# A change to a kernel

A Trainium2 kernel in Tile. Each change is traced through the code before it is run; then its result is given, and at the end why.

## The inputs

From the reference program:

~~~python
D_MODEL = 1024
BATCH = 1
SEQ = 512
DEPTH = 2
N_MIXERS = 2
NORM_EPS = 1e-6
D_RNN = 128 * round(4 * D_MODEL / (3 * 128))
LRU_BLOCKS = 16
LRU_BLOCK = D_RNN // LRU_BLOCKS
LRU_C = 8.0
CONV_WIDTH = 4
FOX_HEADS = 16
FOX_HEAD_DIM = D_MODEL // FOX_HEADS
QUERY_BLOCK = 128
PEER_HEADS = 8
PEER_KEYS = 128
PEER_EXPERTS = PEER_KEYS * PEER_KEYS
PEER_TOPK = 16
PEER_QDIM = 256
PEER_HALF = PEER_QDIM // 2
TOKEN_CHUNK = 128
kernel_name = 'hybrid_rglru_fox_peer_adaln'
~~~

The reference program's inputs, by name, type and shape:

~~~text
x: float32 [1, 512, 1024]
c: float32 [1, 1024]
l0_mix_norm_g: float32 [1024]
l0_mix_mod_w: float32 [1024, 3072]
l0_mix_mod_b: float32 [3072]
l0_lru_in_w: float32 [1024, 2816]
l0_lru_conv_w: float32 [4, 1408]
l0_lru_conv_b: float32 [1408]
l0_lru_ra_w: float32 [16, 88, 88]
l0_lru_ra_b: float32 [1408]
l0_lru_ri_w: float32 [16, 88, 88]
l0_lru_ri_b: float32 [1408]
l0_lru_lambda: float32 [1408]
l0_lru_out_w: float32 [1408, 1024]
l0_ffn_norm_g: float32 [1024]
l0_ffn_mod_w: float32 [1024, 3072]
l0_ffn_mod_b: float32 [3072]
l0_peer_q_w: float32 [1024, 2048]
l0_peer_subkey1: float32 [8, 128, 128]
l0_peer_subkey2: float32 [8, 128, 128]
l0_peer_u: float32 [16384, 1024]
l0_peer_v: float32 [16384, 1024]
l1_mix_norm_g: float32 [1024]
l1_mix_mod_w: float32 [1024, 3072]
l1_mix_mod_b: float32 [3072]
l1_fox_in_w: float32 [1024, 4112]
l1_fox_f_b: float32 [16]
l1_fox_q_norm_g: float32 [64]
l1_fox_k_norm_g: float32 [64]
l1_fox_out_w: float32 [1024, 1024]
l1_ffn_norm_g: float32 [1024]
l1_ffn_mod_w: float32 [1024, 3072]
l1_ffn_mod_b: float32 [3072]
l1_peer_q_w: float32 [1024, 2048]
l1_peer_subkey1: float32 [8, 128, 128]
l1_peer_subkey2: float32 [8, 128, 128]
l1_peer_u: float32 [16384, 1024]
l1_peer_v: float32 [16384, 1024]
~~~

## The kernel

This version passes the check below. Parts that the changes do not touch are left out, as marked.

~~~python
import itertools
import concourse.bass as bass
import concourse.tile as tile
from concourse import mybir
F32 = mybir.dt.float32
F32R = mybir.dt.float32r
BF = mybir.dt.bfloat16
F16 = mybir.dt.float16
I32 = mybir.dt.int32
U32 = mybir.dt.uint32
AF = mybir.ActivationFunctionType
OP = mybir.AluOpType
AX = mybir.AxisListType
PSUM = bass.MemoryType.PSUM
S = 512
D = 1024
TC = S // 128
KD = D // 128
DR = 1408
NR = DR // 128
EPS = 1e-6
FH = 16
FE = 64
NU = 2
LATE = 2
PH = 8
PK = 128
TOPK = 16
ROWN = [TOPK // (i + 1) for i in range(TOPK)]
ROWO = [sum(ROWN[:i]) for i in range(TOPK)]
NCAND = sum(ROWN)
NEG = -3.0e38
NFIRST = 68
XT = 32
EARLY = (4, 0, 0, 2, 0, 2, 2, 2)
NEARLY = sum(EARLY)
PUMP = (4.15, 1.35)
QROWS = 6
LAG = 2
AHEAD = 6
RX = 20
RS = 1.6
GP = ((54.4 + 1.3 * RX) * RS + 119.7 + 1.35 * (XT - RX)) / (NFIRST - 13)
GSCALE = 32768.0
M1 = 6
RING = 8
# ... lines 47 to 56 stand in the diff
def pool(tc, **kw):
    return tc.tile_pool(reuse_waits="tile", **kw)
def padded(pool, n, shape, dtype, **kw):
    size = 1
    for x in shape[1:]:
        size *= x
    t = pool.tile([shape[0], n + size], dtype, **kw)[:, n:]
    return t if len(shape) == 2 else t.rearrange("p (a b c) -> p a b c", b=shape[2], c=shape[3])
def bcast_rows(ap, n, length):
    return bass.AP(tensor=ap.tensor, offset=ap.offset, ap=[[0, n], [1, length]])
def setup(tc, ctx, g, x, c, out):
    nc = tc.nc
    g.tc, g.nc = tc, nc
    g.const = ctx.enter_context(pool(tc, name="const", bufs=1))
    g.hp = ctx.enter_context(pool(tc, name="hp", bufs=1))
    g.wraw = ctx.enter_context(pool(tc, name="wraw", bufs=2))
    g.wsp = ctx.enter_context(pool(tc, name="wsp", bufs=4))
    g.rows = ctx.enter_context(pool(tc, name="rows", bufs=1))
    g.small = ctx.enter_context(pool(tc, name="small", bufs=2))
    g.work = ctx.enter_context(pool(tc, name="work", bufs=2))
    g.dram = ctx.enter_context(pool(tc, name="dram", bufs=1, space=bass.MemoryType.DRAM))
    g.sc = g.const.tile([128, D], F32, name="sc")
    nc.sync.dma_start(g.sc, bcast_rows(c, 128, D))
    nc.scalar.activation(g.sc, g.sc, AF.Silu)
    xs = [g.dram.tile([S, D], F32, name=f"xs{i}") for i in range(3)]
    g.outs = [x[0], *xs, out[0]]
    g.xdram = x[0]
    ji = offsets(g, g.work)
    g.ident = g.const.tile([128, 128], F32, name="ident")
    nc.vector.tensor_scalar(g.ident, ji, 0.0, None, op0=OP.is_equal)
    g.identr = g.const.tile([128, 128], F32R, name="identr")
    nc.vector.tensor_copy(g.identr, g.ident)
    g.mhalf = g.const.tile([128, 1], F32, name="mhalf")
    nc.vector.memset(g.mhalf, -0.5)
    g.spare = g.const.tile([128, 48], F32, name="spare")
    g.order = range(TC)
    g.nw = None
def offsets(g, pool):
    ji = pool.tile([128, 128], I32, name="ji", tag="ji", bufs=1)
    g.nc.gpsimd.iota(ji, pattern=[[1, 128]], base=0, channel_multiplier=-1)
    return ji
def load_x(g, queue):
    for _ in x_loads(g, queue):
        pass
    g.nguard = pool(g.tc, name="nw", bufs=TC, side="right")
    g.nw = g.nguard.__enter__()
    g.rown = {}
def x_loads(g, queue):
    g.xguard = pool(g.tc, name="xp", bufs=1, side="right")
    xp = g.xguard.__enter__()
    g.X = []
    g.xnext = g.outs.pop(0)
    for t in range(TC):
        xt = xp.tile([128, D], F32, name=f"x{t}")
        queue.dma_start(xt, g.xdram[t * 128:(t + 1) * 128, :])
        g.X.append(xt)
        yield
def store_x(g, t, half=None):
    ds = slice(0, D) if half is None else slice(half * 512, half * 512 + 512)
    g.tc.keep_in_program_order(g.nc.scalar.dma_start(g.xnext[t * 128:(t + 1) * 128, ds], g.X[t][:, ds]))
def drop_x(g):
    if g.nw:
        g.nguard.__exit__(None, None, None)
        g.nw = None
    g.xguard.__exit__(None, None, None)
    g.xdram = g.xnext
class Stream:
    def __init__(self, g, items, ahead=3):
        self.g, self.ahead = g, ahead
        self.blocks = [(i, b) for i in items for b in range(i[2])]
        self.raw, self.parts = None, []
        self.n = self.loads = 0
        self.third = None
        self.on_pool = False
        self.next = None
        self.spare = None
        self.hold = None
        self.pin = lambda x: x
        self.folded = None
    def fetch(self):
        (src, shape, n), b = next(x for x in self.blocks[len(self.parts):] if x[1] == 0)
        self.loads += 1
        raw, bufs = self.g.wraw, 2
        if self.third and self.loads % 3 == 0:
            raw, bufs = self.third[self.loads // 3 % len(self.third)], 1
        self.next = raw.tile([128, n, *shape], F32, name="wraw", tag="wraw", bufs=bufs)
        self.g.nc.sync.dma_start(self.next, src)
    def fill(self, last):
        g, nc = self.g, self.g.nc
        last = min(last, len(self.blocks) - 1)
        while len(self.parts) <= last:
            (src, shape, n), b = self.blocks[len(self.parts)]
            if b == 0:
                if self.next is None:
                    self.fetch()
                self.raw, self.next = self.next, None
            raw = self.raw[:, b]
            sp = self.spare or g.wsp
            hi = sp.tile([128, *shape], F32R, name="whi", tag="whi")
            if src is self.folded:
                self.pin(nc.scalar.activation(hi, raw, AF.Copy))
                c = slice(32, 32 + FH)
                self.pin(nc.vector.tensor_sub(hi[:, :, c], raw[:, :, c], hi[:, :, :FH]))
                self.parts.append((hi,))
                continue
            lo = sp.tile([128, *shape], F32R, name="wlo", tag="wlo")
            self.pin(nc.scalar.activation(hi, raw, AF.Copy))
            if self.hold is None:
                self.pin((nc.gpsimd if self.on_pool else nc.vector).tensor_sub(lo, raw, hi))
            else:
                self.hold.append((lo, raw, hi))
            self.parts.append((hi, lo))
# ... lines 169 to 177 left out
def mod_gen(g, pool, mwT, sub, rows, bufs=2, pin=True, queue=None, ring=None, unit=1.2):
# ... lines 179 to 186 left out
    for k, r in enumerate(rows):
# ... lines 188 to 192 left out
        if KD <= r < 2 * KD:
            nc.vector.tensor_scalar(dot, dot, sub.b[:, r:r + 1], 1.0, op0=OP.add, op1=OP.add)
# ... lines 195 to 197 left out
        if k + bufs < len(rows):
            got.append(load(rows[k + bufs]))
        yield unit
def mod_pool(g, pool, mwT, sub, rows, bufs):
    nc = g.nc
    V, A, P = nc.vector, nc.scalar, nc.gpsimd
    pin = g.tc.keep_in_program_order
    if any(KD <= r < 2 * KD for r in rows):
        bg = pool.tile([128, KD], F32, name="mbg", tag="mbg", bufs=1)
        V.scalar_tensor_tensor(bg, sub.b[:, KD:2 * KD], 1.0, sub.g, op0=OP.add, op1=OP.mult)
    def summed(r, wf):
        dot = pool.tile([128, 1], F32, name="qdot", tag="qdot", bufs=4)
        pin(A.activation(wf, wf, AF.Copy, accum_out=dot))
# ... lines 211 to 221 left out
    for k, r in enumerate(rows):
        wf = got.pop(0)
        pin(P.tensor_tensor(wf, wf, g.sc, op=OP.mult))
        late.append((r, wf))
        if len(late) > LAG:
            summed(*late.pop(0))
        if k + bufs - LAG < len(rows):
            got.append(load(rows[k + bufs - LAG]))
# ... lines 230 to 237 left out
    line = g.dram.tile([KD, 128], F32, name="line", tag="line", bufs=2)
    ps = psum.tile([128, S], F32, name="pacc", tag="acc")
# ... lines 240 to 244 left out
def natural(g, psum, h, tokens, out, half, tag="tp", bufs=1):
    ps = psum.tile([128, 4, 128], F32, name="nat", tag=tag, bufs=bufs)
    for k in range(4):
        for i, part in enumerate(h):
# ... lines 249 to 251 left out
def split(g, hi, lo, raw, eng=None):
    g.nc.scalar.activation(hi, raw, AF.Copy)
    (eng or g.nc.vector).tensor_sub(lo, raw, hi)
def norm_first(g, mwT, sub):
    tc, nc = g.tc, g.nc
    V, A, T = nc.vector, nc.scalar, nc.tensor
# ... lines 258 to 262 left out
    with pool(tc, name="mw0", bufs=10) as mw, pool(tc, name="nw", bufs=2) as nw, \
# ... lines 264 to 287 left out
        V.scalar_tensor_tensor(bg, sub.b[:, KD:2 * KD], 1.0, sub.g, op0=OP.add, op1=OP.mult)
# ... lines 289 to 308 left out
        for t in g.order:
# ... lines 310 to 312 left out
            if t < 2:
                columns.append(dot((0, KD + 1)[t]))
        columns.pop(0)()
        w, ps, hold = [], [], []
        def high(b):
            g.stream.spare, g.stream.hold, g.stream.pin = nw if b < 2 else None, hold, pin
            w.append(g.stream.take(0))
            g.stream.spare, g.stream.hold, g.stream.pin = None, None, lambda x: x
        def products(s):
            for b in range(min(s + 1, m)):
                if s == b:
                    ps.append(g.lps.tile([128, S], F32, name="pacc", tag="acc"))
# ... lines 325 to 333 left out
        for k in range(KD):
# ... lines 335 to 339 left out
            if k + 1 < KD:
                if k:
                    columns.append(dot(KD + k + 1))
                columns.append(dot(k + 1))
# ... lines 344 to 355 left out
def normed_rows(g, nw, t, bufs=3):
    nc = g.nc
    V, A = nc.vector, nc.scalar
    X = g.X[t]
    xn = nw.tile([128, D], F32, name="xn", tag="xn", bufs=bufs)
    ss = nw.tile([128, 2], F32, name="ss", tag="ss")
    half = [slice(i * D // 2, (i + 1) * D // 2) for i in range(2)]
    for i in range(2):
        A.activation(xn[:, half[i]], X[:, half[i]], AF.Square, scale=D ** -0.5, accum_out=ss[:, i:i + 1])
    ms = nw.tile([128, 1], F32, name="ms", tag="ms")
    V.tensor_scalar(ms, ss[:, 0:1], ss[:, 1:2], EPS, op0=OP.add, op1=OP.add)
# ... lines 367 to 371 left out
def squares(g, t, i):
    if t not in g.rown:
        g.rown[t] = [g.nw.tile([128, n], F32, name=name, tag=name)
                     for n, name in ((D, "xn"), (2, "ss"), (1, "ms"), (1, "rs"))]
    xn, ss = g.rown[t][:2]
    half = slice(i * D // 2, (i + 1) * D // 2)
    g.tc.keep_in_program_order(g.nc.scalar.activation(xn[:, half], g.X[t][:, half], AF.Square, scale=D ** -0.5,
                                                      accum_out=ss[:, i:i + 1]))
def root(g, t):
    _, ss, ms, rs = g.rown[t]
    pin = g.tc.keep_in_program_order
    pin(g.nc.vector.tensor_scalar(ms, ss[:, 0:1], ss[:, 1:2], EPS, op0=OP.add, op1=OP.add))
# ... lines 384 to 389 left out
def norm(g, cols, ffn):
    tc, nc = g.tc, g.nc
    V, A, T = nc.vector, nc.scalar, nc.tensor
# ... lines 393 to 395 left out
    with pool(tc, name="hw", bufs=2) as nw, pool(tc, name="nps1", bufs=1, space=PSUM) as psum:
# ... lines 397 to 412 left out
        with pool(tc, name="nps0", bufs=1, space=PSUM) as psum0:
# ... lines 414 to 420 left out
            for i in range(int(ffn), 2):
                squares(g, last, i)
            root(g, last)
# ... lines 424 to 443 left out
def proj_early(g, psum, h, m, n=S, between=None):
# ... lines 445 to 447 left out
    ps = [psum.tile([128, S], F32, name="pacc", tag="acc")[:, :n] for _ in range(m)]
# ... lines 449 to 457 left out
def proj_t(g, psum, h, n=S, bank=None, pin=lambda x: x):
    nc = g.nc
    whi, wlo = g.stream.take()
    hhi, hlo = h
    ps = (psum.tile([128, S], F32, name="pacc", tag="acc") if bank is None else bank)[:, :n]
# ... lines 463 to 475 left out
def out_plan(src, nk):
    plan = []
    for half in range(2):
        k = 0
        while k < nk:
            n = 2 if k + 4 <= nk else 1
            m = min(2, nk - k)
            plan.append((src[half][:, k:k + n * m, :], (m, 512), n))
            k += n * m
    return plan
def out_proj(g, psum, y, nk, grow, bg, third):
    T = g.nc.tensor
    yhi, ylo = y
    load_x(g, g.nc.gpsimd)
    for half in range(2):
# ... lines 491 to 493 left out
        held = 2 + half
# ... lines 495 to 509 left out
        for t in range(TC):
# ... lines 511 to 515 left out
            if not half:
                squares(g, t, 0)
                bg.pump(1.2)
            elif t < TC - 1:
                if t:
                    scaled(g, t - 1)
                squares(g, t, 1)
                root(g, t)
# ... lines 524 to 531 left out
    def tile(self, *a, **k):
        self.n += 1
        return self.pools[(self.n - 1) % len(self.pools)].tile(*a, **k)
# ... lines 535 to 559 left out
def lru(g, h, head, conv, bias, lam, during, grow_fn, after):
    tc, nc = g.tc, g.nc
    V, A = nc.vector, nc.scalar
    with pool(tc, name="lruy", bufs=1) as ly:
# ... lines 564 to 566 left out
        with pool(tc, name="lru", bufs=1) as lp, pool(tc, name="lruw", bufs=2) as lw:
# ... lines 568 to 581 left out
            V.tensor_scalar(den, th, 3.0, None, op0=OP.add)
            V.reciprocal(den, den)
            V.tensor_scalar(u, th, -1.0, 1.0, op0=OP.mult, op1=OP.add)
# ... lines 585 to 594 left out
            with pool(tc, name="lps2", bufs=2, space=PSUM) as psum2:
# ... lines 596 to 599 left out
                def gates(chunks):
                    sg, T, m = {}, {}, {}
                    for o in chunks:
                        gh, gl = g.stream.take()
                        ins = [i for i in (o - 1, o, o + 1) if 0 <= i < NR]
                        for w in range(2):
# ... lines 606 to 611 left out
                            sg[o, w] = lw.tile([128, S], F32, name=f"sg{w}", tag=f"sg{w}")
                            A.activation(sg[o, w], ps, AF.Tanh, scale=0.5, bias=gb[:, w, o:o + 1])
                    for o in chunks:
                        r = sg[o, 0]
# ... lines 616 to 618 left out
                    for o in chunks:
                        m[o] = lw.tile([128, S], F32, name="m", tag="m")
                        tc.keep_in_program_order(A.activation(m[o], T[o], AF.Sqrt, scale=0.25))
                    for o in chunks:
                        a, i_ = sg[o, 0], sg[o, 1]
                        V.scalar_tensor_tensor(m[o], a, 1.0, m[o], op0=OP.add, op1=OP.mult)
                        V.scalar_tensor_tensor(i_, i_, 1.0, xc[o], op0=OP.add, op1=OP.mult)
                        V.tensor_mul(m[o], m[o], i_)
                        hs = T[o]
                        V.tensor_tensor_scan(hs, a, m[o], 0.0, op0=OP.mult, op1=OP.add)
                        V.tensor_mul(hs, hs, ge[o])
                        split(g, yhi[:, o, :], ylo[:, o, :], hs)
                for j in range(NR):
# ... lines 632 to 637 left out
                    for k in (2, 1, 0):
                        V.scalar_tensor_tensor(xc[j], xp[:, k:k + S], cv[:, j, k:k + 1], xc[j],
                                               op0=OP.mult, op1=OP.add)
                    xh[j] = lw.tile([128, S], F32R, name="xh", tag="xh", bufs=4)
                    xl[j] = lw.tile([128, S], F32R, name="xl", tag="xl", bufs=4)
                    split(g, xh[j], xl[j], xc[j])
# ... lines 644 to 657 left out
def finish_mixer(g, y, nk, grow, after):
    with pool(g.tc, name="ysp", bufs=1) as yp, pool(g.tc, name="mw", bufs=2) as mw, \
# ... lines 660 to 663 left out
        for k in range(nk):
            split(g, yhi[:, k, :], ylo[:, k, :], y[:, k, :])
        out_proj(g, psum, (yhi, ylo), nk, grow, Background(*after(mw)), mw)
def atanh2(g, out, u, u2):
    V = g.nc.vector
    V.tensor_mul(u2, u, u)
    n = 8
    V.tensor_scalar(out, u2, 2.0 / (2 * n + 1), 2.0 / (2 * n - 1), op0=OP.mult, op1=OP.add)
    for k in range(n - 2, -1, -1):
        V.tensor_mul(out, out, u2)
        V.tensor_scalar(out, out, 2.0 / (2 * k + 1), None, op0=OP.add)
# ... lines 675 to 687 left out
def peer_plan(q_w, sk, uT, v):
# ... lines 689 to 696 left out
    for k in range(-AHEAD // 2, PK // 2):
        if k >= 0:
            plan.append(down[k])
        if k + AHEAD // 2 < PK // 2 and not stored(k + AHEAD // 2):
            plan.append(up[k + AHEAD // 2])
    return plan
def peer(g, norm_fn, u, v, grow_fn, query_rows, nq, last_rows, nd, cost):
    tc, nc = g.tc, g.nc
    V, A, T = nc.vector, nc.scalar, nc.tensor
# ... lines 706 to 711 left out
    with pool(tc, name="pk", bufs=1) as pk:
# ... lines 713 to 724 left out
        def first_up(psum, c, ps=None):
            ps = proj_t(g, psum, h, NX) if ps is None else ps
            at = pa.tile([128, NX], F32, name="at", tag="at", bufs=4)
# ... lines 728 to 731 left out
        for i, c in enumerate(ups_after(0)):
            if i == 2:
                done.append(proj_t(g, None, h, NX, bank))
# ... lines 735 to 762 left out
        def search(hd):
# ... lines 764 to 767 left out
            for i in range(8):
                n = ROWN[i]
                V.tensor_tensor(cand[:, :, ROWO[i]:ROWO[i] + n], v2[:, :, 0:n],
                                v1[:, :, i:i + 1].to_broadcast([128, TC, n]), op=OP.add)
            V.tensor_tensor(cand[:, :, ROWO[8]:NCAND], v1[:, :, 8:16],
                            v2[:, :, 0:1].to_broadcast([128, TC, 8]), op=OP.add)
            for t in range(TC):
                top16(top[:, t, hd, :], pos[:, t, hd, :], cand[:, t, :], NCAND)
        def queries(pw, psum, banks):
# ... lines 777 to 780 left out
            def scores(hd, w, qh, ql, skh, skl):
# ... lines 782 to 787 left out
                turned.append((hd, w, sc))
# ... lines 789 to 800 left out
            for hd in range(PH):
                for w in range(2):
# ... lines 803 to 812 left out
                    todo.append([hd, w, qh, ql])
# ... lines 814 to 833 left out
        def fold(x, n, last):
            while n > 2:
                V.tensor_tensor(x[:, 0:n // 2, :], x[:, 0:n:2, :], x[:, 1:n:2, :], op=OP.add)
                n //= 2
            a, b = (x[:, i, :].rearrange("p (h k) -> p h k", h=PH) for i in range(2))
            V.tensor_tensor(last, a, b, op=OP.add)
        def route_half(t, q):
            if q == 0:
# ... lines 842 to 848 left out
                for w, src in enumerate((d1, idxs[1][:, t])):
# ... lines 850 to 852 left out
                    env["tab"].append(x)
# ... lines 854 to 880 left out
        def weights():
# ... lines 882 to 885 left out
            V.tensor_reduce(gs, ex, axis=AX.X, op=OP.add)
            V.reciprocal(gs, gs)
        def route(t):
# ... lines 889 to 895 left out
            e.append(gt.rearrange("p a b -> p (a b)"))
            if t >= nd - 1:
                ei = (pk if t >= nd else rt).tile([128, 128], I32, name="ei", tag="ei" if t >= nd else "back")
                V.scalar_tensor_tensor(ei, e[0], float(PK), e[1], op0=OP.mult, op1=OP.add)
                e.append(ei)
            yield RS * 1.1
        def looked_up(t, pu, pw, psum):
# ... lines 903 to 912 left out
            def fetch(j):
# ... lines 914 to 926 left out
                rows.append(r)
# ... lines 928 to 958 left out
            V.reciprocal(inv[own], most[own])
# ... lines 960 to 981 left out
        def dense_gates(t, pu, pw, psum, todo):
# ... lines 983 to 989 left out
            for i, s in enumerate((e1, e2, gt)):
# ... lines 991 to 1021 left out
            for b in range(8):
# ... lines 1023 to 1039 left out
                todo.append((t * 8 + b, p2, pg))
            if t == nd - 1:
                products(*todo.pop())
        def gathered(t, out):
# ... lines 1044 to 1047 left out
                rows = env["gat"].tile([128, D], F32, name="rows", tag="gat")
# ... lines 1049 to 1058 left out
            for j in range(128):
# ... lines 1060 to 1062 left out
                if j + RING < 128:
                    ahead.append(fetch(u, j + RING))
# ... lines 1065 to 1067 left out
            for j in range(128):
# ... lines 1069 to 1074 left out
                else:
                    i = V.scalar_tensor_tensor(acc, r, w, acc, op0=OP.mult, op1=OP.add)
                tc.keep_in_program_order(i)
                yield 1.2
            out.append(acc)
# ... lines 1080 to 1092 left out
        for t in range(nd, TC):
            rest.append([])
            late.append(gathered(t, rest[-1]))
# ... lines 1096 to 1119 left out
        with pool(tc, name="vw", bufs=2) as vw, pool(tc, name="vps", bufs=2, space=PSUM) as psum:
# ... lines 1121 to 1197 left out
            for t in range(TC - 1, -1, -1):
# ... lines 1199 to 1204 left out
                for d in range(2):
# ... lines 1206 to 1209 left out
                    add = add_gated(g, t, ds, acc[t][d] if t < nd else rest[t - nd][0][:, ds], env["grow"])
                    if t:
                        add()
                        if g.outs:
                            squares(g, t, d)
                    else:
                        late.append(add)
                for d, add in enumerate(late):
                    add()
# ... lines 1219 to 1223 left out
                elif t:
                    if t < TC - 1:
                        scaled(g, t + 1)
                    root(g, t)
# ... lines 1228 to 1230 left out
def log_sigmoid(g, lp, z, n):
    V, A = g.nc.vector, g.nc.scalar
    a, b, c, d = (lp.tile([n, S], F32, name=f"ls{i}", tag=f"ls{i}") for i in range(4))
    A.activation(a, z, AF.Abs)
    A.activation(a, a, AF.Tanh, scale=0.5)
    V.tensor_scalar(b, a, 3.0, None, op0=OP.add)
    V.reciprocal(b, b)
    V.tensor_scalar(a, a, -1.0, 1.0, op0=OP.mult, op1=OP.add)
    V.tensor_mul(a, a, b)
    atanh2(g, c, a, b)
    V.tensor_scalar(d, z, 0.0, None, op0=OP.min)
# ... lines 1242 to 1249 left out
def fox(g, norm_fn, fb, qg, kg, during, grow_fn, after):
    tc, nc = g.tc, g.nc
    V, A, T = nc.vector, nc.scalar, nc.tensor
    cx = g.dram.tile([FH, 2, 4, S], F32R, name="cx")
    with pool(tc, name="foxy", bufs=1) as fy:
# ... lines 1255 to 1258 left out
        with pool(tc, name="fox", bufs=1) as fp:
# ... lines 1260 to 1262 left out
            def values(half, own, psum, ws, between=None):
                acc = {t: psum.tile([128, 512], F32, name="vacc", tag="vacc", bufs=2) for t in own}
                for i in range(KD // 2):
                    if len(ws) == i:
                        ws.append(g.stream.take(0))
# ... lines 1268 to 1280 left out
            for _ in steps:
                pass
            qgc = fp.tile([128, 1], F32, name="qgc")
            nc.sync.dma_start(qgc, qg)
            kgc = fp.tile([128, 1], F32, name="kgc")
            nc.sync.dma_start(kgc, kg)
            V.tensor_scalar(qgc, qgc, FE ** -0.5, None, op0=OP.mult)
            fbc = fp.tile([FH, 1], F32, name="fbc")
            nc.sync.dma_start(fbc, fb)
            sel = fp.tile([128, 128 + NU * 4 - 2], F32, name="sel")
            V.memset(sel, 0.0)
            for hd in range(2):
                r = NU * 4 - 2 + hd
                V.memset(sel[hd * 64:hd * 64 + 64, r:r + 1], 1.0)
            def chosen(i, u):
                r = NU * 4 - 2 - u * 4 - i * 2
                return sel[:, r:r + 128]
            selT = fp.tile([128, 2, NU, 128], F32R, name="selT")
            mask = fp.tile([128, 128], F32, name="mask")
            V.tensor_scalar(mask, offsets(g, g.work), 0.5, -1.0e30, op0=OP.is_gt, op1=OP.mult)
            with pool(tc, name="foxf", bufs=1) as ff, \
                    pool(tc, name="fps0", bufs=1, space=PSUM) as psum:
                values(0, order[2:], psum, ws)
                ps = psum.tile([128, S], F32, name="pacc", tag="acc")
                wf, = g.stream.take()
                for k in range(KD):
                    for x in h:
                        T.matmul(ps, wf[:, k, :], x[:, k, :], start=(k == 0 and x is hhi), stop=(k == KD - 1 and x is hlo))
                z = ff.tile([FH, S], F32, name="z")
                A.activation(z, ps[32:32 + FH], AF.Copy)
                V.scalar_tensor_tensor(z, ps[:FH], fbc, z, op0=OP.add, op1=OP.add)
                lf = log_sigmoid(g, ff, z, FH)
                one = ff.tile([FH, S], F32, name="one")
                V.tensor_tensor(one, z, z, op=OP.is_equal)
                cum = ff.tile([FH, S], F32, name="cum")
                V.tensor_tensor_scan(cum, one, lf, 0.0, op0=OP.mult, op1=OP.add)
                oner = ff.tile([FH, S], F32R, name="oner")
                V.tensor_copy(oner, one)
                ch = ff.tile([FH, S], F32R, name="ch")
                cl = ff.tile([FH, S], F32R, name="cl")
                split(g, ch, cl, cum)
                nch = ff.tile([FH, S], F32R, name="nch")
                ncl = ff.tile([FH, S], F32R, name="ncl")
                V.tensor_scalar(nch, ch, -1.0, None, op0=OP.mult)
                V.tensor_scalar(ncl, cl, -1.0, None, op0=OP.mult)
                for side, rows in enumerate(((oner, oner, ch, cl), (nch, ncl, oner, oner))):
                    for i, r in enumerate(rows):
                        tc.keep_in_program_order(nc.gpsimd.dma_start(cx[:, side, i, :], r))
                for i in range(2):
                    for u in range(NU):
                        ps = psum.tile([128, 128], F32, name="selps", tag="selps", bufs=2)
                        T.transpose(ps, chosen(i, u), g.ident)
                        A.activation(selT[:, i, u, :], ps, AF.Copy)
                ws = []
                values(1, order[:2], eps, ws)
                values(1, order[2:], psum, ws)
            eguard.__exit__(None, None, None)
            with pool(tc, name="foxw", bufs=2) as fw, \
                    pool(tc, name="fps", bufs=2, space=PSUM) as psum:
                pin = tc.keep_in_program_order
                n = S // NU
                stacks, pending = {}, []
                count = {"chunk": 0, "slot": 0}
                def product(*a, **k):
                    pin(T.matmul(*a, **k))
                def soon(chunks, act, slot=0):
                    pending.append((count["chunk"] + chunks, slot, act))
                def proj(done):
                    whi, wlo = g.stream.take()
                    ps = psum.tile([128, S], F32, name="pacc", tag="acc")
                    for k in range(KD):
                        product(ps, whi[:, k, :], hhi[:, k, :], start=(k == 0), stop=False)
                        product(ps, whi[:, k, :], hlo[:, k, :], start=False, stop=False)
                        product(ps, wlo[:, k, :], hhi[:, k, :], start=False, stop=(k == KD - 1))
                        if k == KD - 1:
                            done(ps)
                        yield
                def early_gate(j):
                    def done(ps):
                        A.activation(y[:, j, :], ps, AF.Tanh, scale=0.5)
                    return proj(done)
                def late_gate(j):
                    def done(ps):
                        sg = fw.tile([128, S], F32, name="sg", tag="sq", bufs=1)
                        A.activation(sg, ps, AF.Tanh, scale=0.5)
                        soon(0, lambda: V.scalar_tensor_tensor(y[:, j, :], sg, 1.0, y[:, j, :], op0=OP.add, op1=OP.mult),
                             (j + 1) * 8 + LAGP + LAGS)
                    return proj(done)
                def pair(j, lag):
                    ss = psum.tile([128, n], F32, name="ssq", tag="n", bufs=1)
                    raw, root = [], []
                    def evicted(i, gc):
                        def done(ps):
                            sq = fw.tile([128, S], F32, name="sq", tag="sq", bufs=1)
                            A.activation(sq, ps, AF.Square)
                            raw.append(fw.tile([128, S], F32, name="raw", tag=f"raw{i}"))
                            A.activation(raw[i], ps, AF.Copy, scale=gc)
                            soon(SQL, lambda: squares(i, sq))
                        return done
                    def squares(i, sq):
                        for u in range(NU):
                            product(ss, chosen(i, u), sq[:, u * n:(u + 1) * n], start=(i == 0 and u == 0),
                                    stop=(i == 1 and u == NU - 1))
                        if i == 1:
                            V.tensor_scalar(ss, ss, 1.0 / FE, EPS, op0=OP.mult, op1=OP.add)
                            V.reciprocal(ss, ss)
                            A.activation(ss, ss, AF.Sqrt)
                            root.extend(fw.tile([128, n], F32R, name=x, tag=x, bufs=1) for x in ("rh", "rl"))
                            split(g, *root, ss)
                            soon(lag, lambda: scaled_by(0))
                            soon(lag + 2, lambda: scaled_by(1))
                            soon(lag + 2, lambda: stacked(j, raw), (j - 1) * 8)
                    def scaled_by(i):
                        b = psum.tile([128, S], F32, name="rsb", tag="n", bufs=1)
                        for u in range(NU):
                            us = slice(u * n, (u + 1) * n)
                            product(b[:, us], selT[:, i, u, :], root[0], start=True, stop=False)
                            product(b[:, us], selT[:, i, u, :], root[1], start=False, stop=True)
                        V.tensor_mul(raw[i], raw[i], b)
                    for i, gc in enumerate((qgc, kgc)):
                        yield from proj(evicted(i, gc))
                def stacked(j, raw):
                    qn, kn = raw
                    stacks[j] = []
                    for par in range(2):
                        own = slice(par * 64, par * 64 + 64)
                        oth = slice(64 - par * 64, 128 - par * 64)
                        hd = j * 2 + par
                        qs = fw.tile([128, S], F32R, name="qs", tag="qs", bufs=4)
                        qx = fw.tile([68, S], F32R, name="qx", tag="qx", bufs=4)
                        A.activation(qs[own], qn[own], AF.Copy)
                        V.tensor_sub(qs[oth], qn[own], qs[own])
                        A.activation(qx[0:64], qn[own], AF.Copy)
                        nc.gpsimd.dma_start(qx[64:68], cx[hd, 0])
                        stacks[j].append([qs, qx])
                    for par in range(2):
                        own = slice(par * 64, par * 64 + 64)
                        oth = slice(64 - par * 64, 128 - par * 64)
                        hd = j * 2 + par
                        ks = fw.tile([128, S], F32R, name="ks", tag="ks", bufs=4)
                        kx = fw.tile([68, S], F32R, name="kx", tag="kx", bufs=4)
                        A.activation(ks[own], kn[own], AF.Copy)
                        A.activation(ks[oth], kn[own], AF.Copy)
                        V.tensor_sub(kx[0:64], kn[own], ks[own])
                        nc.gpsimd.dma_start(kx[64:68], cx[hd, 1])
                        stacks[j][par] += [ks, kx]
                def fillers():
                    yield from pair(0, 12)
                    for j in range(LATE):
                        yield from early_gate(j)
                    yield from pair(1, LAGR)
                    for j in range(2, KD):
                        yield from pair(j, LAGR)
                    for j in range(LATE, KD):
                        yield from late_gate(j)
                bg = Background(*during(fw))
                fill = fillers()
                live = [True]
                def due(every=False):
                    k = 0
                    while k < len(pending):
                        c, slot, act = pending[k]
                        if count["slot"] >= slot and (every or count["chunk"] >= c):
                            pending.pop(k)
                            act()
                        else:
                            k += 1
                def step(m=1):
                    for _ in range(m):
                        if live[0]:
                            live[0] = next(fill, 0) is None
                        count["chunk"] += 1
                        due()
                class Head:
                    pass
                def scores(x, qb):
                    if qb == 0:
                        if x.par == 0:
                            x.vs = fw.tile([128, TC, 4, 64], F32R, name="vs", tag="vs")
                            x.vj = vt[:, :, x.j * 128:(x.j + 1) * 128]
                            split(g, x.vs[:, :, 0:4:3, :], x.vs[:, :, 1:3, :], x.vj.rearrange("p t (a b) -> p t a b", b=64))
                        x.pt = []
                    m = (qb + 1) * 128
                    qsl = slice(qb * 128, m)
                    qs, qx, ks, kx = stacks[x.j][x.par]
                    sc = psum.tile([128, S], F32, name="s", tag="s")
                    product(sc[:, :m], qs[:, qsl], ks[:, :m], start=True, stop=False)
                    product(sc[:, :m], qx[:, qsl], kx[:, :m], start=False, stop=True)
                    V.tensor_add(sc[:, qsl], sc[:, qsl], mask)
                    nm = fw.tile([128, 1], F32, name="nm", tag="nm", bufs=4)
                    V.tensor_reduce(nm, sc[:, :m], axis=AX.X, op=OP.max, negate=True)
                    p = fw.tile([128, S], F32, name="p", tag="p", bufs=LAGP + 2)
                    l = fw.tile([128, 1], F32, name="l", tag="l", bufs=4)
                    A.activation(p[:, :m], sc[:, :m], AF.Exp, bias=nm, accum_out=l)
                    V.reciprocal(l, l)
                    V.tensor_scalar(p[:, :m], p[:, :m], l, None, op0=OP.mult)
                    return p
                def turned(x, qb, p):
                    tp = psum.tile([128, TC, 128], F32, name="tp", tag="tp")
                    for kb in range(qb + 1):
                        pin(T.transpose(tp[:, kb, :], p[:, kb * 128:kb * 128 + 128], g.ident))
                    half = qb // 2
                    if qb == 2 * half:
                        x.pt.append([fw.tile([128, qb + 2, 256], F32R, name=f"{t}{half}", tag=f"{t}{half}", bufs=1)
                                     for t in ("pth", "ptl")])
                    pth, ptl = x.pt[half]
                    hsl = slice(qb % 2 * 128, qb % 2 * 128 + 128)
                    split(g, pth[:, :qb + 1, hsl], ptl[:, :qb + 1, hsl], tp[:, :qb + 1, :])
                def summed(x, half):
                    if half == 0:
                        x.o = psum.tile([128, S], F32, name="o", tag="o", bufs=1)
                    nk = 2 * half + 2
                    for kb in range(nk):
                        first = max(0, kb - 2 * half) * 128
                        v = x.vs[:, kb, 2 * x.par:2 * x.par + 2, :].rearrange("p a b -> p (a b)")
                        for w in x.pt[half]:
                            product(x.o[:, half * 256 + first:half * 256 + 256], v, w[:, kb, first:],
                                    start=(kb == 0 and w is x.pt[half][0]), stop=(kb == nk - 1 and w is x.pt[half][1]))
                    if half == 0:
                        return
                    own = slice(x.par * 64, x.par * 64 + 64)
                    oth = slice(64 - x.par * 64, 128 - x.par * 64)
                    yj = y[own, x.j, :].rearrange("p (a b) -> p a b", b=128)
                    to = x.vj[own] if x.j < LATE else yj
                    parts = [x.o[w].rearrange("p (a b) -> p a b", b=128) for w in (own, oth)]
                    A.activation(to, parts[1], AF.Copy)
                    V.tensor_tensor(to, parts[0], to, op=OP.add)
                    if x.j < LATE:
                        V.scalar_tensor_tensor(yj, yj, 1.0, to, op0=OP.add, op1=OP.mult)
                step(4 * KD + LATE * KD)
                heads, before = [], []
                pace = 0.0
                slots = 8 * KD
                while True:
                    i = count["slot"]
                    hd, qb = divmod(i, TC)
                    now = None
                    if i < slots:
                        x = Head()
                        x.j, x.par = divmod(hd, 2)
                        if qb == 0:
                            if x.par:
                                x.vs, x.vj = heads[-1].vs, heads[-1].vj
                            heads.append(x)
                        x = heads[-1]
                        now = (x, qb, scores(x, qb))
                    elif not pending and not live[0]:
                        break
                    pace += PACE
                    m = int(pace)
                    pace -= m
                    step(m - m // 2)
                    before.append(now)
                    was = before.pop(0) if len(before) > LAGP else None
                    if was:
                        turned(*was)
                    step(m // 2)
                    at = (i - LAGP - LAGS) % TC, (i - LAGP - LAGS) // TC
                    if at[0] in (1, 3) and 0 <= at[1] < 2 * KD:
                        summed(heads[at[1]], at[0] // 2)
                    count["slot"] += 1
                    due()
                    if i % 6 == 2:
                        bg.pump(1.2)
                    if i == slots - 8:
                        grow = grow_fn(psum)
                bg.finish()
        finish_mixer(g, y, KD, grow, after)
def model(tc, *aps):
    from contextlib import ExitStack
    a = dict(zip(NAMES, aps))
    g = Ctx()
    subs = ("l0_mix", "l0_ffn", "l1_mix", "l1_ffn")
    with ExitStack() as ctx:
        setup(tc, ctx, g, a["x"], a["c"], a["out"])
# ... lines 1556 to 1599 left out
def layouts(inp):
# ... lines 1601 to 1624 left out
    for w, name in enumerate(("l0_lru_ra_w", "l0_lru_ri_w")):
# ... lines 1626 to 1665 left out
def kernel(**inputs):
# ... lines 1667 to 1671 left out
    aps = [nc.dram_tensor(k, v.shape, mybir.dt.from_np(v.dtype), kind="ExternalInput").ap() for k, v in arrays.items()]
    aps.append(nc.dram_tensor("out_0_dram", (1, S, D), F32, kind="ExternalOutput").ap())
# ... lines 1674 to 1677 left out
~~~

## The check

Each version is built for the chip and then run in the instruction-level simulator with its race detector on. The run must end, and the outputs must be finite and agree with the reference within bounds. A version can fail by a data race, a semaphore race, a deadlock, NaN or inf, wrong values, a read of memory that it has not written, or a refusal by the build. The simulator fills memory that was never written with NaN and refuses most reads of bytes that still belong to an earlier tile. Tile gives a tile its slot at its first write; tiles of one tag take their slots in the order in which the code first writes them, while other ready work may be reordered; a deadlock over slots is found when the kernel is built.

## Change 1, to the kernel above

~~~diff
--- before.py
+++ after.py
@@ -47,10 +47,10 @@
 MB = 2
 LP = 1.55
 AT = 4
-LAGR = 5
+LAGR = 8
 LAGP = 2
-LAGS = 1
-SQL = 4
+LAGS = 2
+SQL = 5
 PACE = 2.15
 class Ctx:
     pass
~~~

### Trace

1. The diff has one hunk of three constants.
   - LAGR goes from 5 to 8. It is the delay passed to `pair(j, LAGR)` for j ≥ 1, and governs `scaled_by` (PSUM tag "n", bufs=1) and `stacked`.
   - LAGS goes from 1 to 2. It governs the slot at which `summed` runs (tags pth0/ptl0/pth1/ptl1, o) and the gate threshold.
   - SQL goes from 4 to 5. It governs when `squares` runs (tag sq, PSUM tag "n").
   - No shape or operand changes.

2. Clock. `step` does `next(fill, 0)`, then `count["chunk"] += 1`, then `due()`. A projection yields 8 times, so a pair starting at chunk s calls its q `done` while the count is s+7 and its k `done` at s+15. The fillers are pair 0 at 0, two early gates at 16 to 31, pair 1 at 32, pair 2 at 48, pair 3 at 64, back to back up to pair 7 at 128.

3. SQL and tag sq (bufs=1). `sq` is written at s+7 and read by `squares` at s+12; the next write is at s+15. In `late_gate`, `sg` shares the tag. Gate 6 is done near chunk 183, about slot 62, beyond its threshold 7·8+4=60, so its reader comes before gate 7's write at 191. The single slot suffices.

4. LAGS. `turned` for head h runs at slots 4h+2 to 4h+5. `summed` now needs (i−4)%4 in (1, 3): half 0 at i=4h+5, half 1 at 4h+7. The next writes of pth0 and pth1 are at 4h+6 and 4h+8, after those reads. In slot 4h+5 `turned` writes half 1 of the same head, a different tag. `x.o` spans 4h+5 to 4h+7 and next starts at 4h+9. `vs` has two buffers: pair j writes at slot 8j, while pair j−2 was last read at 4(2j−3)+7=8j−5. The last head, 15, is summed at slot 67, and gate 7 waits for slot 68, so `pending` keeps the loop alive until then. LAGS closes.

5. LAGR and `stacked`: does a stack arrive before its scores? `stacked` runs at s+30. Pair 1 gives 62 against about chunk 65 at slot 8. Pair 2 gives 78 against 82 at slot 16. Pair 7 gives 158 against 168 at slot 56. `raw` has two buffers: pair j+2 writes at s+39, after the last read at s+30. These close.

6. PSUM tag "n", bufs=1. Two kinds of tile share it: `ss = psum.tile([128, n], F32, name="ssq", tag="n", bufs=1)`, held from `squares(0)` through `squares(1)` and `split(g, *root, ss)`, and `b = psum.tile([128, S], F32, name="rsb", tag="n", bufs=1)`, held within one `scaled_by`. Does the next pair's `ss` begin only after both `b` tiles?
   - Old values: `squares(1)` at s+19, `scaled_by` at s+24 and s+26, next pair's `squares(0)` at s+23+4=s+27. One chunk of room.
   - New values: `squares(1)` at s+20, `scaled_by(0)` at s+28, `scaled_by(1)` at s+30, next pair's `squares(0)` at s+23+5=s+28.

7. Pair 1, s=32. At chunk 60 `pending` holds `scaled_by(0)`, queued at 52, ahead of pair 2's `squares(0)`, queued at 55. So b0 of pair 1 is written first and freed by its `tensor_mul`, then pair 2's `ss` takes the only slot. At chunk 62 `scaled_by(1)` of pair 1 issues the first matmul into b1. At chunk 68 `squares(1)` of pair 2 issues the remaining accesses of `ss`.

8. Can the scheduler get round that? `product` is `pin(T.matmul(*a, **k))`, so b1's matmul stands before `squares(1)`'s matmuls in the TensorE order. b1 needs the slot; the slot is released only after the last reader of pair 2's `ss`; that reader needs `squares(1)`'s matmuls, which stand behind b1. The cycle closes and recurs for later pairs.

9. Pair 0 uses lag 12: `scaled_by(1)` at 34, against pair 1's `squares(0)` at 39+5=44. No cycle there, so pair 1 to pair 2 is the first.

10. The cycle of steps 7 and 8 depends on program order and one slot, not on timing, so it would be met on every schedule, when slots are assigned at build. No earlier fault was found. A deadlock is the expected failure.

Verdict before the run: it deadlocks (chance of passing: 3 in 100).

### Result

The version deadlocked.

~~~text
DeadlockException: Deadlock detected!
Tile vs_16152 (needed by I-16153, InstActivation from kernel.py::253) is waiting for a slot of tag 'vs' (without tag= or offset=, a tile's tag is its name) of pool 'foxw' (bufs=2); all of that tag's slots are held by vs_15571, vs_15847.
Tile wraw_16256 (needed by I-16257, InstDMACopy from kernel.py::143) is waiting for a slot of tag 'wraw' (without tag= or offset=, a tile's tag is its name) of pool 'wraw' (bufs=2); all of that tag's slots are held by wraw_15690, wraw_15965.
Tile mw_15879 (needed by I-15880, InstDMACopy from kernel.py::183) is waiting for a slot of tag 'gat' of pool 'foxw' (bufs=1); all of that tag's slots are held by mw_15651.
Tile whi_15828 (needed by I-15830, InstActivation from kernel.py::163) is waiting for a slot of tag 'whi' (without tag= or offset=, a tile's tag is its name) of pool 'wsp' (bufs=4); all of that tag's slots are held by whi_15471, whi_15536, whi_15586, whi_15692.
Tile rsb_15765 (needed by I-15766, InstMatmult from kernel.py::1345) is waiting for a slot of tag 'n' of pool 'fps' (bufs=1); all of that tag's slots are held by ssq_15585.
If the tiles on a line above must be live at the same time, raise bufs= for their tag or give some of them another tag.
  line 1674, in kernel: with tile.TileContext(nc) as tc:
~~~

## Trying a fix

Steps 6 to 8 found this fault: `rsb_15765`, needed by the matmul I-15766, is `b` of `scaled_by(1)`, and `ssq_15585` holding tag `n` of `fps` is the next pair's `ss`. `scaled_by(1)` must precede the next `squares(0)`; eight occupied PSUM banks leave no second slot.

~~~diff
--- before.py
+++ after.py
@@ -1389,5 +1389,5 @@
                             split(g, *root, ss)
                             soon(lag, lambda: scaled_by(0))
-                            soon(lag + 2, lambda: scaled_by(1))
+                            soon(lag, lambda: scaled_by(1))
                             soon(lag + 2, lambda: stacked(j, raw), (j - 1) * 8)
                     def scaled_by(i):
~~~

Both `scaled_by` calls, queued at s+20, run at s+28 ahead of the next pair's `squares(0)`, queued at s+23. Each `b` then ends in its `tensor_mul` before the next tile of tag `n` begins. `stacked` stays at s+30, and LAGR, LAGS and SQL keep their new values. Pair 0 ends its scaling at 32, before 44. No tile is added. The remaining risk is a second fault in left-out lines; the printed counts for `raw`, `vs` and the gates close. Chance of passing: 92 in 100.

The patched version passed the check.

The run confirms that the order of `scaled_by` was the fault; the patched version was not run on a chip. The patch cures it but gives up the two-chunk gap between the scalings. At s+28 only the order in `pending` keeps them ahead. By the same counts, issuing both pairs of `ss` matmuls together at s+20, after the second projection, would keep the gap: the next `ss` would then open at s+36, after `scaled_by(1)` at s+30. That needs two `sq` buffers.

## Why change 1 failed

The deciding rule is that a tile takes its one slot at its first write, and tiles of one tag are first written in code order. A tile whose last accesses are pinned behind another tile's first write therefore cannot hold the slot that the other needs. The first part comes from the slot statement under "The check", the second from `product`. Before the change, LAGR=5 and SQL=4 issued the second `b` one chunk ahead of the next `ss`.

On a chip. The build stops while the instructions are being ordered, so no program exists and nothing reaches a chip.

The trace in hindsight. Steps 6 to 8 decided it, and their counts came out the same when recounted. Step 9 names pair 1 to pair 2. The message's order agrees: `ss` is created when pair 2 starts at chunk 48, in slot 0, just after that slot's `vs`, which fits `vs_15571` followed by `ssq_15585`.

Step 8 takes the meaning of `keep_in_program_order` from its name, since its definition is not printed; the deadlock supports that reading. The failing run did not test the closures of steps 3 to 5. The patched version keeps all three new constants and passed the check, so those closures held there, though no run tested any of them alone.

To carry over. When a delay changes in a software pipeline, lay out first write and last read of every tile sharing a one-buffer tag, across neighbouring iterations. Where pinned instructions fix the order, an accumulator opened early and finished late must not straddle the turn of another tile of the same one-buffer tag.
